# A change to a kernel

A Trainium2 kernel in Tile. Each change is traced through the code before it is run; then its result is given, and at the end why.

## The reference

~~~python
import math
import jax, jax.numpy as jnp
from jax import lax
import numpy as np
D_MODEL = 1024
BATCH = 1
SEQ = 1024
DEPTH = 2
CHUNK = 64
PAST_CHUNKS = 8
BAND = (PAST_CHUNKS + 1) * CHUNK
PAD = PAST_CHUNKS * CHUNK
N_LAYERS_A = DEPTH // 2
N_LAYERS_B = DEPTH - N_LAYERS_A
HEAD_DIM = 64
A_HEADS = D_MODEL // HEAD_DIM
A_WIDTH = A_HEADS * HEAD_DIM
MAX_REL = 128
B_HEADS = D_MODEL // (2 * HEAD_DIM)
B_WIDTH = B_HEADS * 2 * HEAD_DIM
ROT_DIM = HEAD_DIM // 4
ROPE_THETA = 500000.0
Q_BLOCK = 128
RMS_EPS = 1e-6
NEG_INF = -1e30
kernel_name = "yoco_chunked_relpos_diff_attention_trunk"
def rmsnorm(t, g):
    tf = t.astype(jnp.float32)
    y = tf * lax.rsqrt(jnp.mean(tf * tf, axis=-1, keepdims=True) + RMS_EPS)
    return (y * g.astype(jnp.float32)).astype(t.dtype)
def partial_rope(t, positions):
    half = ROT_DIM // 2
    inv_freq = jnp.power(jnp.float32(ROPE_THETA), -jnp.arange(half, dtype=jnp.float32) * 2.0 / ROT_DIM)
    ang = positions.astype(jnp.float32)[..., None] * inv_freq
    ang = ang.reshape(ang.shape[:2] + (1,) * (t.ndim - 3) + (half,))
    cos = jnp.cos(ang).astype(t.dtype)
    sin = jnp.sin(ang).astype(t.dtype)
    t1 = t[..., :half]
    t2 = t[..., half:ROT_DIM]
    return jnp.concatenate([t1 * cos - t2 * sin, t2 * cos + t1 * sin, t[..., ROT_DIM:]], axis=-1)
def chunk_band_attention(q, k, v, positions, rel_bias):
    B, S, H, dh = q.shape
    n_chunks = S // CHUNK
    scale = 1.0 / math.sqrt(dh)
    qt = q.transpose(0, 2, 1, 3).reshape(B, H, n_chunks, CHUNK, dh).transpose(2, 0, 1, 3, 4)
    kp = jnp.pad(k.transpose(0, 2, 1, 3), ((0, 0), (0, 0), (PAD, 0), (0, 0)))
    vp = jnp.pad(v.transpose(0, 2, 1, 3), ((0, 0), (0, 0), (PAD, 0), (0, 0)))
    posp = jnp.pad(positions, ((0, 0), (PAD, 0)))
    def one_chunk(args):
        qc, c = args
        start = c * CHUNK
        kb = lax.dynamic_slice_in_dim(kp, start, BAND, axis=2)
        vb = lax.dynamic_slice_in_dim(vp, start, BAND, axis=2)
        kpos = lax.dynamic_slice_in_dim(posp, start, BAND, axis=1)
        qpos = lax.dynamic_slice_in_dim(positions, start, CHUNK, axis=1)
        valid = (start + jnp.arange(BAND)) >= PAD
        rel = jnp.clip(qpos[:, :, None] - kpos[:, None, :], -MAX_REL, MAX_REL) + MAX_REL
        bias = jnp.take(rel_bias, rel, axis=1).transpose(1, 0, 2, 3)
        s = jnp.einsum('bhqd,bhkd->bhqk', qc, kb).astype(jnp.float32) * scale
        s = s + bias.astype(jnp.float32)
        s = jnp.where(valid[None, None, None, :], s, NEG_INF)
        p = jax.nn.softmax(s, axis=-1)
        return jnp.einsum('bhqk,bhkd->bhqd', p.astype(vb.dtype), vb)
    out = lax.map(one_chunk, (qt, jnp.arange(n_chunks)))
    return out.transpose(1, 0, 3, 2, 4).reshape(B, S, H * dh)
def diff_attention(q, k, v, lam):
    B, S, H, _, dh = q.shape
    n_blocks = S // Q_BLOCK
    scale = 1.0 / math.sqrt(dh)
    qb = q.transpose(0, 2, 3, 1, 4).reshape(B, H, 2, n_blocks, Q_BLOCK, dh).transpose(3, 0, 1, 2, 4, 5)
    kchunk = jnp.arange(S) // CHUNK
    def one_block(args):
        qblk, bi = args
        s = jnp.einsum('bhmqd,bhmkd->bhmqk', qblk, k).astype(jnp.float32) * scale
        qchunk = (bi * Q_BLOCK + jnp.arange(Q_BLOCK)) // CHUNK
        mask = kchunk[None, :] <= qchunk[:, None]
        s = jnp.where(mask[None, None, None], s, NEG_INF)
        p = jax.nn.softmax(s, axis=-1)
        a = p[:, :, 0] - lam * p[:, :, 1]
        return jnp.einsum('bhqk,bhkd->bhqd', a.astype(v.dtype), v)
    out = lax.map(one_block, (qb, jnp.arange(n_blocks)))
    return out.transpose(1, 0, 3, 2, 4).reshape(B, S, H, 2 * dh)
def setup_inputs(seed: int = 0) -> dict:
    key = jax.random.key(seed)
    ks = jax.random.split(key, 20)
    f32 = jnp.float32
    nrm = lambda k, shp, s: jax.random.normal(k, shp, f32) * s
    x = jax.random.normal(ks[0], (BATCH, SEQ, D_MODEL), f32)
    offset = jax.random.randint(ks[1], (BATCH, 1), 0, 64, dtype=jnp.int32) * CHUNK
    positions = (offset + jnp.arange(SEQ, dtype=jnp.int32)[None, :]).astype(jnp.int32)
    return {
        "x": x,
        "positions": positions,
        "a_norm_pre": 1.0 + nrm(ks[2], (N_LAYERS_A, D_MODEL), 0.01),
        "a_w_in": nrm(ks[3], (N_LAYERS_A, D_MODEL, 4 * A_WIDTH), D_MODEL ** -0.5),
        "a_rel_bias": nrm(ks[4], (N_LAYERS_A, A_HEADS, 2 * MAX_REL + 1), 0.5),
        "a_w_out": nrm(ks[5], (N_LAYERS_A, A_WIDTH, D_MODEL), A_WIDTH ** -0.5),
        "a_norm_post": 1.0 + nrm(ks[6], (N_LAYERS_A, D_MODEL), 0.01),
        "kv_norm": 1.0 + nrm(ks[7], (D_MODEL,), 0.01),
        "kv_w": nrm(ks[8], (D_MODEL, 2 * B_WIDTH), D_MODEL ** -0.5),
        "b_norm_pre": 1.0 + nrm(ks[9], (N_LAYERS_B, D_MODEL), 0.01),
        "b_w_in": nrm(ks[10], (N_LAYERS_B, D_MODEL, 2 * B_WIDTH), D_MODEL ** -0.5),
        "b_lambda_q1": nrm(ks[11], (N_LAYERS_B, HEAD_DIM), 0.1),
        "b_lambda_k1": nrm(ks[12], (N_LAYERS_B, HEAD_DIM), 0.1),
        "b_lambda_q2": nrm(ks[13], (N_LAYERS_B, HEAD_DIM), 0.1),
        "b_lambda_k2": nrm(ks[14], (N_LAYERS_B, HEAD_DIM), 0.1),
        "b_subln": 1.0 + nrm(ks[15], (N_LAYERS_B, 2 * HEAD_DIM), 0.01),
        "b_w_out": nrm(ks[16], (N_LAYERS_B, B_WIDTH, D_MODEL), B_WIDTH ** -0.5),
        "b_norm_post": 1.0 + nrm(ks[17], (N_LAYERS_B, D_MODEL), 0.01),
    }
def reference(x, positions, a_norm_pre, a_w_in, a_rel_bias, a_w_out, a_norm_post,
              kv_norm, kv_w, b_norm_pre, b_w_in, b_lambda_q1, b_lambda_k1,
              b_lambda_q2, b_lambda_k2, b_subln, b_w_out, b_norm_post):
    B, S, _ = x.shape
    h = x
    k_sh = None
    v_sh = None
    for layer in range(DEPTH):
        if layer < N_LAYERS_A:
            i = layer
            u = rmsnorm(h, a_norm_pre[i])
            proj = u @ a_w_in[i]
            q, k, v, g = jnp.split(proj, 4, axis=-1)
            q = q.reshape(B, S, A_HEADS, HEAD_DIM)
            k = k.reshape(B, S, A_HEADS, HEAD_DIM)
            v = v.reshape(B, S, A_HEADS, HEAD_DIM)
            o = chunk_band_attention(q, k, v, positions, a_rel_bias[i])
            y = (o * jax.nn.silu(g)) @ a_w_out[i]
            h = h + rmsnorm(y, a_norm_post[i])
            if layer == N_LAYERS_A - 1:
                kv = rmsnorm(h, kv_norm) @ kv_w
                ks_, vs_ = jnp.split(kv, 2, axis=-1)
                ks_ = partial_rope(ks_.reshape(B, S, B_HEADS, 2, HEAD_DIM), positions)
                k_sh = ks_.transpose(0, 2, 3, 1, 4)
                v_sh = vs_.reshape(B, S, B_HEADS, 2 * HEAD_DIM).transpose(0, 2, 1, 3)
        else:
            j = layer - N_LAYERS_A
            lam_init = 0.8 - 0.6 * math.exp(-0.3 * layer)
            lam = (jnp.exp(jnp.sum(b_lambda_q1[j].astype(jnp.float32) * b_lambda_k1[j].astype(jnp.float32)))
                   - jnp.exp(jnp.sum(b_lambda_q2[j].astype(jnp.float32) * b_lambda_k2[j].astype(jnp.float32)))
                   + lam_init)
            u = rmsnorm(h, b_norm_pre[j])
            proj = u @ b_w_in[j]
            q, g = jnp.split(proj, 2, axis=-1)
            q = partial_rope(q.reshape(B, S, B_HEADS, 2, HEAD_DIM), positions)
            o = diff_attention(q, k_sh, v_sh, lam)
            o = rmsnorm(o, b_subln[j]) * (1.0 - lam_init)
            y = (o.reshape(B, S, B_WIDTH) * jax.nn.silu(g)) @ b_w_out[j]
            h = h + rmsnorm(y, b_norm_post[j])
    return h
_drawn_inputs = setup_inputs
def setup_inputs(seed=0):
    import zlib
    import numpy as np
    out = dict(_drawn_inputs(seed))
    spreads = {}
    factors = {'a_norm_pre': 3.009,
     'a_norm_post': 5.557,
     'kv_norm': 7.52,
     'b_norm_pre': 7.511,
     'b_subln': 8.0,
     'b_norm_post': 8.0}
    for name, (base, spread) in spreads.items():
        noise = np.random.default_rng([zlib.crc32(name.encode()), seed]).standard_normal(out[name].shape)
        drawn = base * np.exp(spread * noise) if base else spread * noise
        out[name] = __import__('jax').numpy.asarray(drawn.astype(out[name].dtype))
    for name, factor in factors.items():
        out[name] = (out[name] * factor).astype(out[name].dtype)
    return out
~~~

## The kernel

This version passes the check below. Parts that the changes do not touch are left out, as marked.

~~~python
import heapq
import math
from collections import defaultdict
from contextlib import ExitStack
import concourse.bass as bass
import concourse.tile as tile
from concourse import mybir
from concourse.masks import make_identity
from concourse._compat import with_exitstack
F32 = mybir.dt.float32
F32R = mybir.dt.float32r
BF16 = mybir.dt.bfloat16
I32 = mybir.dt.int32
AF = mybir.ActivationFunctionType
ALU = mybir.AluOpType
AX = mybir.AxisListType
PSUM = bass.MemoryType.PSUM
DRAM = bass.MemoryType.DRAM
S = 1024
D = 1024
P = 128
NT = S // P
NC = D // P
AH = 16
NREL = 257
EPS = 1e-6
NEG = -1.0e30
BIG = 3.0e38
LAM_INIT = 0.8 - 0.6 * math.exp(-0.3 * 1)
INV2PI = 1.0 / (2.0 * math.pi)
RMAGIC = 12582912.0
def _split_two_pi(bits, n):
    out, rem = [], 2.0 * math.pi
    for k in range(n):
        e = math.floor(math.log2(abs(rem)))
        q = 2.0 ** (e - bits + 1)
        c = math.floor(rem / q) * q
        out.append(c)
        rem -= c
    out.append(rem)
    return out
TWO_PI_PARTS = _split_two_pi(11, 3)
def bcast_rows(ap, n):
    return ap.broadcast_to([P, n])
class Ticks:
    def __init__(self):
        self.pos = self.seq = 0
        self.pre = defaultdict(list)
        self.post = defaultdict(list)
        self.filler = None
    def at(self, t, fn):
        self.pre[max(t, self.pos)].append(fn)
    def after(self, t, fn, rank=1):
        self._put(max(t, self.pos), fn, rank)
    def later(self, k, fn, rank=1):
        self._put(self.pos + k, fn, rank)
    def _put(self, t, fn, rank):
        self.seq += 1
        heapq.heappush(self.post[t], (rank, self.seq, fn))
# ... lines 60 to 75 left out
    def run(self, n, per):
        for _ in range(n):
            self.tick(per)
    def drain(self, per):
        while self.tick(per):
            pass
@with_exitstack
def trunk(ctx, tc, x, positions, a_norm_pre, a_w_in, a_rel_rev, a_w_out, a_norm_post,
# ... lines 84 to 86 left out
    V, A, G, T = nc.vector, nc.scalar, nc.gpsimd, nc.tensor
    dma = nc.sync.dma_start
    adma = nc.scalar.dma_start
    K = Ticks()
    START = 5
    AV = 4
# ... lines 93 to 98 left out
    cp = ctx.enter_context(tc.tile_pool(name="const", bufs=1))
    mp = ctx.enter_context(tc.tile_pool(name="main", bufs=2))
    dp = ctx.enter_context(tc.tile_pool(name="scratch", bufs=1, space=DRAM))
    psS = ctx.enter_context(tc.tile_pool(name="psS", bufs=1, space=PSUM))
    psP = ctx.enter_context(tc.tile_pool(name="psP", bufs=2, space=PSUM))
    psT = ctx.enter_context(tc.tile_pool(name="psT", bufs=3, space=PSUM))
    psV = ctx.enter_context(tc.tile_pool(name="psV", bufs=1, space=PSUM))
    bias_t = [dp.tile([NT + 1, P, 640], F32, name=f"bias_t{h}") for h in range(AH)]
    rev = dp.tile([AH, 383], F32, name="rev")
    skew = [dp.tile([P * 383], F32, name=f"skew{h}") for h in range(AH)]
    otA = [dp.tile([D, 256], F32, name=f"otA{p}") for p in range(4)]
    otB = [dp.tile([D, 256], F32, name=f"otB{p}") for p in range(4)]
    hsc = [dp.tile([P, D], F32, name=f"hsc{t}") for t in range(NT)]
    trig = dp.tile([3, 8, S], F32, name="trig")
    wcut = [dp.tile([P, 2, D], F32, name=f"wcut{k}") for k in range(32)]
    R1 = cp.tile([P, 16, 1024], F32R, name="R1")
    R2 = cp.tile([P, 16, 1024], F32R, name="R2")
    ident = cp.tile([P, P], F32, name="ident")
    mhalf = cp.tile([P, 1], F32, name="mhalf")
    mone = cp.tile([P, 1], F32, name="mone")
    halfpi = cp.tile([P, 1], F32, name="halfpi")
    def st():
        return mp.tile([P, 1], F32, tag="st", name="st", bufs=20)
    def acc_tile():
        return psP.tile([P, 512], F32, tag="pp", name="acc")
    def tp_tile():
        return psT.tile([P, 512], F32, tag="tp", name="tp")
    def av_tile():
        return psV.tile([P, 512], F32, tag="av", name="av")
    def transpose(dst, src):
        T.transpose(dst, src, ident)
    def inverse(a):
        r = st()
        G.tensor_tensor(out=r, in0=a, in1=mone, op=ALU.pow)
        return r
    def rstd_of(sums, n):
        r = st()
        if len(sums) == 2:
            G.tensor_scalar(out=r, in0=sums[0], scalar1=sums[1], scalar2=1.0 / n, op0=ALU.add, op1=ALU.mult)
            G.tensor_scalar(out=r, in0=r, scalar1=1.0, scalar2=EPS, op0=ALU.mult, op1=ALU.add)
        else:
            G.tensor_scalar(out=r, in0=sums[0], scalar1=1.0 / n, scalar2=EPS, op0=ALU.mult, op1=ALU.add)
        G.tensor_tensor(out=r, in0=r, in1=mhalf, op=ALU.pow)
        return r
    def sumsq(src, dump):
        ss = st()
        A.activation(dump, src, AF.Square, accum_out=ss)
        return ss
    def hi_of(src, hi):
        A.copy(out=hi, in_=src)
    def lo_of(src, hi, lo):
        V.tensor_tensor(out=lo, in0=src, in1=hi.bitcast(F32), op=ALU.subtract)
    def w_tile(name):
        return mp.tile([P, NC, P], F32R, tag="w", name=name, bufs=6)
    def w_split(w):
        hi, lo = w_tile("whi"), w_tile("wlo")
        K.later(0, lambda: hi_of(w, hi), 2)
        K.later(1, lambda: lo_of(w, hi, lo), 2)
        return hi, lo
    class Weights:
        def __init__(self, specs):
            self.specs, self.raw, self.cut = specs, {}, {}
        def load(self, k, queue=adma):
            if k < len(self.specs) and k not in self.raw:
                view, n = self.specs[k]
                self.raw[k] = w_tile("wst").bitcast(F32)
                queue(out=self.raw[k], in_=view[n])
        def ready(self, k):
            return k in self.cut
        def split(self, k):
            self.load(k + 1)
            self.cut[k] = w_split(self.raw[k])
    class Prepared:
        def __init__(self, specs):
            self.specs, self.cut, self.begun = specs, {}, set()
        def prepare(self, k):
            view, n, gain = self.specs[k]
            w = mp.tile([P, D], F32, tag="h", name="w", bufs=4)
            w3 = w.rearrange("p (c n) -> p c n", n=P)
            adma(out=w3, in_=view[n])
            def cut():
                hi = mp.tile([P, D], F32, tag="h", name="wh", bufs=4)
                K.later(0, lambda: hi_of(w, hi.bitcast(F32R)))
                K.later(1, lambda: lo_of(w, hi.bitcast(F32R), w.bitcast(F32R)), 2)
                K.later(3, lambda: [dma(out=wcut[k][:, 0, :], in_=hi), dma(out=wcut[k][:, 1, :], in_=w)])
            def scaled(half):
                c = slice(half * 4, half * 4 + 4)
                G.tensor_tensor(out=w3[:, c, :], in0=w3[:, c, :],
                                in1=gain[:, c].unsqueeze(2).broadcast_to([P, 4, P]), op=ALU.mult)
            for half in range(2):
                K.later(6 + half, lambda half=half: scaled(half), 2)
            K.later(8, cut)
        def load(self, k, queue=adma):
            if k < len(self.specs) and k not in self.cut:
                self.cut[k] = w_tile("whi"), w_tile("wlo")
                for l in range(2):
                    queue(out=self.cut[k][l].bitcast(F32), in_=wcut[k][:, l, :].rearrange("p (c n) -> p c n", n=P))
        def ready(self, k):
            return k in self.begun
        def split(self, k):
            self.begun.add(k)
            self.load(k + 1)
    def mm_group(w, xT):
        hi, lo = w
        acc = acc_tile()
        for c in range(NC):
            T.matmul(acc, lhsT=hi[:, c, :], rhs=xT(0, c), start=(c == 0), stop=False)
            yield acc
            T.matmul(acc, lhsT=hi[:, c, :], rhs=xT(1, c), start=False, stop=False)
            yield acc
            T.matmul(acc, lhsT=lo[:, c, :], rhs=xT(0, c), start=False, stop=(c == NC - 1))
            yield acc
    ORDER = ((0, 0), (1, 0), (0, 1), (1, 1), (2, 0), (3, 0), (2, 1), (3, 1))
    def proj_stream(W, xT, done, slow, quarters=False):
        seq = [(u, kind, half) for u in range(8) for kind, half in ORDER]
        if quarters:
            yield from mm_quarters(W, xT(0), done)
        for n, (u, kind, half) in enumerate(seq):
            if quarters and n < 2:
                continue
            m = 0
            for acc in mm_group(W.cut[4 * u + kind], xT(half)):
                m += 1
                if m == 2 and n + 1 < len(seq):
# ... lines 223 to 225 left out
                if m == 24:
                    done(u, kind, half, acc)
                yield
                if n >= 61 and m % slow == 0:
                    yield
    def mm_quarters(W, xT, done):
        accs = [acc_tile(), acc_tile()]
        for part in range(2):
            cs = slice(part * 256, part * 256 + 256)
            for kind in range(2):
                hi, lo = W.cut[kind]
                m = 0
                for c in range(NC):
                    for w, l in ((hi, 0), (hi, 1), (lo, 0)):
                        T.matmul(accs[kind][:, cs], lhsT=w[:, c, :], rhs=xT(l, c)[:, cs],
                                 start=(m == 0), stop=(m == 23))
                        m += 1
# ... lines 243 to 246 left out
    pcol = cp.tile([P, 8], I32, name="pcol")
    p0 = cp.tile([P, 1], I32, name="p0")
    dma(out=pcol, in_=positions.rearrange("o (p j) -> p (o j)", j=8))
    adma(out=p0, in_=positions[:, 0:1].broadcast_to([P, 1]))
    rr = cp.tile([AH, 383], F32, name="rr")
    adma(out=rr[:, 127:383], in_=rel[:, 0:256])
    xts = {}
    def x_load(t):
        if t < 4:
            xts[t] = mp.tile([P, D], F32, tag="h", name="xt", bufs=4)
        elif t < 7:
            xts[t] = lp.tile([P, D], F32, tag="s", name="xt", bufs=4)
        else:
            xts[t] = lp.tile([P, D], F32, tag="bb", name="xt", bufs=3)
        dma(out=xts[t], in_=x2[t * P:(t + 1) * P, :])
    x_load(0)
    gbc = mp.tile([P, D], F32, tag="gbc", name="gbc", bufs=1)
    dma(out=gbc, in_=a_norm_pre.broadcast_to([P, D]))
    x_load(1)
    WA = Weights([(w_in_a, kc * NC + u) for u in range(8) for kc in (1, 0, 2, 3)])
# ... lines 267 to 276 left out
    def x_rstd(t):
        return rstd_of([sumsq(xts[t], R2[:, 10 + t % 2, :])], D)
    frame = cp.tile([P, 8], I32, name="frame")
    G.iota(frame, pattern=[[1, 8]], base=0, channel_multiplier=8)
    ph = cp.tile([P, 8], I32, name="ph")
    pl = cp.tile([P, 8], I32, name="pl")
    p0h = cp.tile([P, 2], I32, name="p0h")
    dh = cp.tile([P, 8], F32, name="dh")
    dl = cp.tile([P, 8], F32, name="dl")
    p0f = cp.tile([P, 2], F32, name="p0f")
    fr = cp.tile([P, 8], F32, name="fr")
    dev = cp.tile([P, 1], F32, name="dev")
    V.tensor_scalar(out=ph, in0=pcol, scalar1=16, scalar2=None, op0=ALU.arith_shift_right)
    V.tensor_scalar(out=pl, in0=pcol, scalar1=65535, scalar2=None, op0=ALU.bitwise_and)
    V.tensor_scalar(out=p0h[:, 0:1], in0=p0, scalar1=16, scalar2=None, op0=ALU.arith_shift_right)
    V.tensor_scalar(out=p0h[:, 1:2], in0=p0, scalar1=65535, scalar2=None, op0=ALU.bitwise_and)
    V.tensor_copy(out=p0f, in_=p0h)
    V.tensor_copy(out=fr, in_=frame)
    V.tensor_copy(out=dh, in_=ph)
    V.tensor_copy(out=dl, in_=pl)
    V.tensor_scalar(out=dh, in0=dh, scalar1=p0f[:, 0:1], scalar2=65536.0, op0=ALU.subtract, op1=ALU.mult)
    V.scalar_tensor_tensor(out=dl, in0=dl, scalar=p0f[:, 1:2], in1=fr, op0=ALU.subtract, op1=ALU.subtract)
    V.tensor_tensor(out=dl, in0=dl, in1=dh, op=ALU.add)
    V.tensor_tensor(out=dl, in0=dl, in1=dl, op=ALU.mult)
    V.tensor_reduce(out=dev, in_=dl, axis=AX.X, op=ALU.max)
    fps = tp_tile()
    transpose(fps[0:1, 0:P], dev)
    flf = cp.tile([1, 1], F32, name="flf")
    fli = cp.tile([1, 1], I32, name="fli")
    V.tensor_reduce(out=flf, in_=fps[0:1, 0:P], axis=AX.X, op=ALU.max)
    V.tensor_scalar(out=flf, in0=flf, scalar1=1.0, scalar2=None, op0=ALU.min)
    V.tensor_copy(out=fli, in_=flf)
    V.tensor_scalar(out=rr[:, 127:383], in0=rr[:, 127:383], scalar1=8.0, scalar2=None, op0=ALU.mult)
    V.tensor_copy(out=rr[:, 0:127], in_=rr[:, 127:128].broadcast_to([AH, 127]))
    dma(out=rev, in_=rr)
# ... lines 312 to 317 left out
    with tc.tile_pool(name="general", bufs=1) as gp, tc.If(flag > 0):
        general_bias(nc, tc, gp, positions, rel, bias_t)
    lp = ctx.enter_context(tc.tile_pool(name="late", bufs=2))
    lsum = cp.tile([P, 2], F32, name="lsum")
    nlam = cp.tile([P, 1], F32, name="nlam")
    sub = cp.tile([P, 1], F32, name="sub")
    kvg = cp.tile([P, NC], F32, name="kvg")
    bng = cp.tile([P, NC], F32, name="bng")
    fq = cp.tile([P, 1], F32, name="fq")
    cells = {}
    def small_loads():
        lt = lp.tile([P, 512], F32, tag="g", name="lt", bufs=2)
        cells["lv"] = lv = lt[:, 0:256].rearrange("p (k n) -> p k n", n=64)
        cells["lprod"] = lt[:, 256:384].rearrange("p (k n) -> p k n", n=64)
        for k, a in enumerate((lq1, lk1, lq2, lk2)):
            dma(out=lv[:, k, :], in_=a.broadcast_to([P, 64]))
        dma(out=sub, in_=b_subln.rearrange("o p -> p o"))
        dma(out=kvg, in_=kv_norm.rearrange("(c p) -> p c", p=P))
        dma(out=bng, in_=b_norm_pre[0].rearrange("(c p) -> p c", p=P))
        dma(out=fq, in_=rope_freq)
    def small_work():
        lv, lprod = cells["lv"], cells["lprod"]
        V.tensor_tensor(out=lprod, in0=lv[:, 0::2, :], in1=lv[:, 1::2, :], op=ALU.mult)
        V.tensor_reduce(out=lsum, in_=lprod, axis=AX.X, op=ALU.add)
        A.activation(lsum, lsum, AF.Exp)
        V.tensor_scalar(out=nlam, in0=lsum[:, 1:2], scalar1=lsum[:, 0:1], scalar2=-LAM_INIT,
                        op0=ALU.subtract, op1=ALU.add)
        V.tensor_scalar(out=sub, in0=sub, scalar1=0.5 * (1.0 - LAM_INIT), scalar2=None, op0=ALU.mult)
    def bias_skew(h):
        dma(out=skew[h].rearrange("(o p x) -> o p x", o=1, x=383),
            in_=rev[h:h + 1].unsqueeze(1).broadcast_to([1, P, 383]))
    def bias_build(h, k):
        def part1():
            b = mp.tile([P, D], F32, tag="h", name="b", bufs=4)
            dma(out=b[:, 384:640], in_=skew[h][127:127 + P * 382].rearrange("(p x) -> p x", x=382)[:, 0:256])
            K.later(7, lambda: part2(b))
        def part2(b):
            V.tensor_copy(out=b[:, 0:384], in_=b[:, 384:385].broadcast_to([P, 384]))
            V.memset(b[64:128, 0:64], NEG)
            V.memset(b[0:64, 576:640], NEG)
            dma(out=bias_t[h][NT], in_=b[:, 0:640])
        K.later(k, lambda: bias_skew(h))
        K.later(k + 4, part1)
    def uT_dst(R, t):
        half, k = t // 4, (t % 4) * P
        return lambda hl, cg: R[:, half * 8 + cg * 4:half * 8 + cg * 4 + 4, hl * 512 + k:hl * 512 + k + P]
    def uT(R):
        return lambda half: lambda hl, c: R[:, half * 8 + c, hl * 512:(hl + 1) * 512]
    def transposed(u, cg, dst, spare=False):
        pt = acc_tile() if spare else tp_tile()
        for k in range(4):
            c = cg * 4 + k
            transpose(pt[:, k * P:(k + 1) * P], u[:, c * P:(c + 1) * P])
        pv = pt.rearrange("p (c n) -> p c n", n=P)
        K.later(0, lambda: hi_of(pv, dst(0, cg)), 0)
        K.later(1, lambda: lo_of(pv, dst(0, cg), dst(1, cg)), 0)
    def norm_in(t, k):
        def b():
            xt = xts[t]
            r = x_rstd(t) if t not in xr else xr[t]
            K.later(1, lambda: V.scalar_tensor_tensor(out=xt, in0=xt, scalar=r, in1=gbc,
                                                      op0=ALU.mult, op1=ALU.mult), 0)
            for cg in range(2):
                K.at(K.pos + 2 + (t > 1) + cg, lambda cg=cg: transposed(xt, cg, uT_dst(R1, t)))
        K.after(k, b)
    def slots_of(R):
        def qq(half, head):
            return R[:, half * 8 + head, :].rearrange("p (l n) -> p l n", l=2)
        def ks(par):
            return R[:, par * 8 + 2:par * 8 + 4, :]
        def vv(par, half):
            return R[:, par * 8 + 4 + half, :].rearrange("p (b n) -> p b n", b=4)
        def pt(ring):
            ptc[0] += 1
            return R[:, ring[ptc[0] % len(ring)], :].rearrange("p (l n) -> p l n", l=2)
        return qq, ks, vv, pt
    qqA, ksA, vvA, ptA = slots_of(R2)
    qqB, ksB, vvB, ptB = slots_of(R1)
    ptc = [0]
    def halves(m):
        return slice(64 * m, 64 * m + 64), slice(64 - 64 * m, 128 - 64 * m)
    def split_q(src, qq, half, k):
        def lo():
            for m in range(2):
                r, o = halves(m)
                q = qq(half, m)
                lo_of(src[r, :], q[r, 0, :], q[r, 1, :])
                dma(out=q[o].bitcast(F32), in_=q[r].bitcast(F32))
        def hi():
            for m in range(2):
                r, o = halves(m)
                hi_of(src[r, :], qq(half, m)[r, 0, :])
        K.later(k, hi)
        K.later(k + 1, lo)
    def split_k(src, kt, k):
        def hi():
            for m in range(2):
                r, o = halves(m)
                hi_of(src[r, :], kt[r, m, :])
        def lo():
            for m in range(2):
                r, o = halves(m)
                lo_of(src[r, :], kt[r, m, :], kt[o, m, :])
        K.later(k, hi)
        K.later(k + 1, lo)
    def v_tokens(acc, view, hi, lo):
        vt = lp.tile([P, 512], F32, tag="px", name="vt", bufs=3)
        K.later(0, lambda: A.copy(out=vt, in_=acc))
        def tr():
            pt = tp_tile()
            for b in range(4):
                transpose(pt[:, b * P:(b + 1) * P], vt[:, b * P:(b + 1) * P])
            pv = view(pt)
            K.later(0, lambda: hi_of(pv, hi))
            K.later(1, lambda: lo_of(pv, hi, lo))
        K.at(K.pos + 2, tr)
    def gate(acc, gl):
        th = lp.tile([P, 512], F32, tag="px", name="th", bufs=3)
        g = lp.tile([P, 512], F32, tag="g", name="g", bufs=2)
        gl.append(g)
        K.later(0, lambda: A.activation(th, acc, AF.Tanh, scale=0.5))
        K.later(1, lambda: V.scalar_tensor_tensor(out=g, in0=th, scalar=1.0, in1=acc, op0=ALU.add, op1=ALU.mult))
    def store(dst, u, ot):
        dma(out=dst[u * P:(u + 1) * P, :], in_=ot)
        stored[dst.name] += 1
    gA = defaultdict(list)
    gB = defaultdict(list)
    def doneA(u, kind, half, acc):
        par = u % 2
        if kind == 0:
            split_k(acc, ksA(par)[:, :, half * 512:half * 512 + 512], 0)
        elif kind == 2:
            v = vvA(par, half).rearrange("p b (h l n) -> p b h l n", h=2, l=2)
            v_tokens(acc, lambda pt: pt.rearrange("p (b h n) -> p b h n", b=4, h=2),
                     v[:, :, :, 0, :], v[:, :, :, 1, :])
        elif kind == 1:
            split_q(acc, qqA, half, 0)
        else:
            gate(acc, gA[u])
    def qk(qq, ks, head, i, j0):
        sp = psS.tile([P, 1024], F32, tag="sp", name="sp")
        q = qq(i // 4, head)
        w = (i + 1 - j0) * P
        c0 = P if w == 5 * P else 0
        for a, b in ((c0, min(512, c0 + w)), (512, c0 + w)):
            for l in range(2):
                if a < b:
                    T.matmul(sp[:, a:b], lhsT=q[:, l, (i % 4) * P:(i % 4 + 1) * P],
                             rhs=ks[:, head, j0 * P + a - c0:j0 * P + b - c0],
                             start=(l == 0), stop=(l == 1))
        return sp[:, c0:c0 + w]
    def scores(sp, add, w):
        s = lp.tile([P, 1024], F32, tag="s", name="s", bufs=4)
        mx = st()
        V.tensor_tensor_reduce(out=s[:, 0:w], in0=sp, in1=add, op0=ALU.add,
                               op1=ALU.min, scale=-0.125, scalar=BIG, accum_out=mx)
        return s, mx
    def expo(s, mx, w):
        sums = st()
        A.activation(s[:, 0:w], s[:, 0:w], AF.Exp, bias=mx, scale=-1.0, accum_out=sums)
        return sums
    def attA(u, base):
        par = u % 2
        for sidx in range(8):
            pr, hh = sidx // 2, sidx % 2
            attA_pair(u, par, pr, hh, base + 6 * sidx)
    avs = {}
    def attA_pair(u, par, pr, hh, t0):
        i0, i1 = 2 * pr, 2 * pr + 1
        sm = {}
        def head(i, t):
            j0 = max(0, i - 4)
            w = (i + 1 - j0) * P
            cell = {}
            def load():
                bt = lp.tile([P, 1024], F32, tag="bb", name="bt", bufs=3)
                dma(out=bt[:, 640 - w:640],
                    in_=bias_t[2 * u + hh][bass.ds(flag * (i - NT) + NT, 1)]
                    .rearrange("o p c -> (o p) c")[:, 640 - w:640])
                cell["b"] = bt
            def mm():
                cell["sp"] = qk(qqA, ksA(par), hh, i, j0)
            def red():
                cell["s"], cell["mx"] = scores(cell["sp"], cell["b"][:, 640 - w:640], w)
                sm[i] = (cell["s"], j0)
            def ex():
                sums = expo(cell["s"], cell["mx"], w)
                r = inverse(sums)
                s = cell["s"]
                G.tensor_scalar(out=s[:, 0:w], in0=s[:, 0:w], scalar1=r, scalar2=0.5,
                                op0=ALU.mult, op1=ALU.mult)
# ... lines 509 to 526 left out
        def batch(b, grp, t):
            def tr():
                tp = tp_tile()
                col = 0
                for j, iis in grp:
                    for i in iis:
                        s, j0 = sm[i]
                        transpose(tp[:, col:col + P], s[:, (j - j0) * P:(j - j0 + 1) * P])
                        col += P
                pt = ptA((14, 15, 6, 7) if u < 7 else (15, 14))
                K.later(0, lambda: hi_of(tp[:, 0:col], pt[:, 0, 0:col]))
                K.later(1, lambda: lo_of(tp[:, 0:col], pt[:, 0, 0:col], pt[:, 1, 0:col]), 0)
                K.at(K.pos + (4 if u < 7 else 3), lambda: av(pt))
            def av(pt):
# ... lines 541 to 544 left out
                for n_, (j, iis) in enumerate(grp):
# ... lines 546 to 549 left out
                    for l in range(2):
                        T.matmul(acc[:, o0:o0 + n], lhsT=vvA(par, j // 4)[:, j % 4, hh * P:(hh + 1) * P],
                                 rhs=pt[:, l, col:col + n], start=(first and l == 0),
                                 stop=(last and l == 1))
                    col += n
# ... lines 555 to 557 left out
        def combine(acc):
            tt = lp.tile([P, 256], F32, tag="o", name="tt", bufs=3)
            ot = lp.tile([P, 256], F32, tag="o", name="ot", bufs=3)
            g = gA[u][pr // 2][:, (pr % 2) * 256:(pr % 2 + 1) * 256]
            def c1():
                A.copy(out=tt[0:64, :], in_=acc[64:128, 0:256])
                A.copy(out=tt[64:128, :], in_=acc[0:64, 256:512])
            def c2():
                V.tensor_tensor(out=ot[0:64, :], in0=acc[0:64, 0:256], in1=tt[0:64, :], op=ALU.add)
                V.tensor_tensor(out=ot[64:128, :], in0=acc[64:128, 256:512], in1=tt[64:128, :], op=ALU.add)
            def c3():
                G.tensor_tensor(out=ot, in0=ot, in1=g, op=ALU.mult)
                K.later(1, lambda: store(otA[pr], u, ot))
# ... lines 571 to 575 left out
    def wout(view, R, n, k):
        def chunks(c):
            cs = slice(n * 512, (n + 1) * 512)
            w = mp.tile([P, 2, 512], F32, tag="h", name="w", bufs=4)
            adma(out=w, in_=view[:, c:c + 2, cs])
            hi = R[:, n * 8 + c:n * 8 + c + 2, 0:512]
            lo = R[:, n * 8 + c:n * 8 + c + 2, 512:1024]
            K.later(4, lambda: hi_of(w, hi), 2)
            K.later(5, lambda: lo_of(w, hi, lo), 2)
        for c in range(0, NC, 2):
            K.after(k + (3, 2)[n] * (c // 2), lambda c=c: chunks(c))
    stored = defaultdict(int)
    class OutTiles:
        def __init__(self, src):
            self.src, self.raw, self.cut = src, {}, {}
        def load(self, t):
            if t < NT:
                src = self.src[t // 2]
                assert stored[src.name] == 8
                o = w_tile("oT").bitcast(F32)
                dma(out=o, in_=src.rearrange("(c p) n -> p c n", p=P)[:, :, (t % 2) * P:(t % 2 + 1) * P])
                self.raw[t] = o
        def split(self, t):
            o = self.raw[t]
            hi, lo = w_tile("ohi"), w_tile("olo")
            G.tensor_scalar(out=hi, in0=o, scalar1=1.0, scalar2=1.0, op0=ALU.mult, op1=ALU.mult)
            K.later(1, lambda: lo_of(o, hi, lo), 2)
            self.cut[t] = (hi, lo)
    OUT = [(0, 0), (1, 0), (0, 1), (1, 1)] + [(t, n) for t in range(2, NT) for n in range(2)]
    def out_stream(O, R, gpost, res, dst, more):
        ys, fin = {}, {}
        for gi, (t, n) in enumerate(OUT):
            hi, lo = O.cut[t]
            y = acc_tile()
            ys[t, n] = y
            m = 0
            for c in range(NC):
                for lhs, l in ((hi, 0), (hi, 1), (lo, 0)):
# ... lines 614 to 616 left out
                    if m == 2:
                        if gi + 1 < len(OUT) and OUT[gi + 1][0] not in O.cut:
                            O.split(OUT[gi + 1][0])
                        if n == 1:
                            h = mp.tile([P, D], F32, tag="h", name="hres", bufs=4)
# ... lines 622 to 630 left out
    def scaled(y, g):
        yg = lp.tile([P, 512], F32, tag="px", name="yg", bufs=3)
        dump = lp.tile([P, 512], F32, tag="px", name="dump", bufs=3)
        ss = sumsq(y, dump)
        V.tensor_tensor(out=yg, in0=y, in1=g, op=ALU.mult)
        return yg, ss
    def finish(t, first, second, h, dst, more):
        def a():
            r = rstd_of([first[1], second[1]], D)
            def b(n):
                cs = slice(n * 512, (n + 1) * 512)
                V.scalar_tensor_tensor(out=h[:, cs], in0=(first, second)[n][0], scalar=r, in1=h[:, cs],
                                       op0=ALU.mult, op1=ALU.add)
                dma(out=dst[:, cs], in_=h[:, cs])
            K.later(1, lambda: [b(0), b(1)], 0)
            if more is not None:
                K.later(2 if t == NT - 1 else 5, lambda: more(t, h))
        K.later(0, a)
    def trig_tables(step):
        tmp = lp.tile([P, 512], F32, tag="mask", name="tmp", bufs=1)
# ... lines 651 to 653 left out
        def ts(o, i, s1, s2, op0, op1=None):
            return lambda: V.tensor_scalar(out=o, in0=i, scalar1=s1, scalar2=s2, op0=op0,
                                           **({} if op1 is None else {"op1": op1}))
        def madd(m, c):
            return lambda: V.scalar_tensor_tensor(out=ang, in0=m, scalar=-c, in1=ang, op0=ALU.mult, op1=ALU.add)
        def put(k, t):
            dma(out=trig[k].rearrange("f (c n) -> (f c) n", c=16), in_=t)
        todo = [lambda: V.tensor_copy(out=ang, in_=ang.bitcast(I32)), ts(ang, ang, fq, None, ALU.mult)]
        for rnd in range(2):
            todo.append(ts(n, ang, INV2PI, RMAGIC, ALU.mult, ALU.add))
            todo.append(ts(n, n, -RMAGIC, None, ALU.add))
            if rnd == 0:
                todo.append(ts(na, n, 1.0 / 512.0, RMAGIC, ALU.mult, ALU.add))
                todo.append(ts(na, na, -RMAGIC, 512.0, ALU.add, ALU.mult))
                todo.append(lambda: V.tensor_tensor(out=n, in0=n, in1=na, op=ALU.subtract))
            for c in TWO_PI_PARTS:
                if rnd == 0:
                    todo.append(madd(na, c))
                todo.append(madd(n, c))
        todo.append(ts(ang, ang, math.pi, -math.pi, ALU.min, ALU.max))
        todo.append(ts(n, ang, -1.0, None, ALU.mult))
        todo.append(lambda: V.tensor_tensor(out=n, in0=n, in1=ang, op=ALU.min))
# ... lines 676 to 679 left out
        todo.append(ts(na, ang, -1.0, None, ALU.mult))
        todo.append(lambda: put(2, na))
        for k, f in enumerate(todo):
            K.later(6 + step * k, f, 2)
    rot = {}
    def layer_b_tiles():
        for k, nm in enumerate(("cos", "sin")):
            rot[nm] = lp.tile([P, S], F32, tag="bb", name=nm, bufs=3)
            G.memset(rot[nm], 1.0 - k)
            for m in (0, 8, 64, 72):
                dma(out=rot[nm][m:m + 8, :], in_=trig[0 if k == 0 else 1 + (m % 64 == 0)])
        rot["mask"] = mask = lp.tile([P, S], BF16, tag="mask", name="mask", bufs=1)
        G.memset(mask, 0.0)
        G.memset(mask[0:64, S - 64:S], NEG)
        for k in range(2):
            rot[k] = lp.tile([P, 512], F32, tag=f"sw{k}", name=f"sw{k}", bufs=1)
            G.memset(rot[k], 0.0)
    swc = [0]
    def rope(acc, half, first, then):
        cs = slice(half * 512, (half + 1) * 512)
        xs = lp.tile([P, 512], F32, tag="px", name="xs", bufs=3)
        xc = lp.tile([P, 512], F32, tag="px", name="xc", bufs=3)
        w = rot[swc[0] % 2]
        swc[0] += 1
        def a():
            A.copy(out=xs, in_=acc)
            for m in (0, 64):
                dma(out=w[m:m + 8, :], in_=xs[m + 8:m + 16, :])
                dma(out=w[m + 8:m + 16, :], in_=xs[m:m + 8, :])
        K.later(0, a)
        K.later(0, lambda: V.tensor_tensor(out=xc, in0=acc, in1=rot["cos"][:, cs], op=ALU.mult), 2)
        k = 5 if first else 6
        K.later(3, lambda: G.tensor_tensor(out=w, in0=w, in1=rot["sin"][:, cs], op=ALU.mult))
        K.later(k, lambda: V.tensor_tensor(out=xc, in0=xc, in1=w, op=ALU.add))
        then(xc, k + 1)
    def doneB(u, kind, half, acc):
        par = u % 2
        if kind == 0:
            rope(acc, half, u == 0, lambda xs, k: split_k(xs, ksB(par)[:, :, half * 512:half * 512 + 512], k))
        elif kind == 2:
            v = vvB(par, half).rearrange("p b (l n) -> p b l n", l=2)
            v_tokens(acc, lambda pt: pt.rearrange("p (b n) -> p b n", b=4), v[:, :, 0, :], v[:, :, 1, :])
        elif kind == 1:
            rope(acc, half, u == 0, lambda xs, k: split_q(xs, qqB, half, k))
        else:
            gate(acc, gB[u])
    def attB(u, base):
        par = u % 2
        for i in range(NT):
            attB_block(u, par, i, base + 6 * i + (max(0, 1 - i) if u == 0 else 0))
    def attB_block(u, par, i, t0):
        w = (i + 1) * P
        cell = {}
        def part(m, t):
            def mm():
                cell["sp"] = qk(qqB, ksB(par), m, i, 0)
            def red():
                cell[m] = scores(cell["sp"], rot["mask"][:, S - w:S], w)
            def ex():
                cell[m, "sum"] = expo(*cell[m], w)
            K.at(t, mm)
            K.after(t, red, 0)
            K.after(t + 1, ex, 1)
        def norm():
            cell["r0"] = inverse(cell[0, "sum"])
        def mix():
            s0, s1 = cell[0][0], cell[1][0]
            cell["nc"] = st()
            r1 = st()
            V.reciprocal(out=r1, in_=cell[1, "sum"])
            V.tensor_scalar(out=cell["nc"], in0=cell[0, "sum"], scalar1=r1, scalar2=nlam,
                            op0=ALU.mult, op1=ALU.mult)
            V.scalar_tensor_tensor(out=s0[:, 0:w], in0=s1[:, 0:w], scalar=cell["nc"], in1=s0[:, 0:w],
                                   op0=ALU.mult, op1=ALU.add)
        part(0, t0)
        part(1, t0 + 3)
        K.after(t0 + 5, norm)
        K.after(t0 + 6, mix, 1)
        nbat = (i + 4) // 4
        def batch(b, t):
            j0 = 4 * b
            nb = min(4, i + 1 - j0)
            def tr():
                tp = tp_tile()
                s0 = cell[0][0]
                for k in range(nb):
                    transpose(tp[:, k * P:(k + 1) * P], s0[:, (j0 + k) * P:(j0 + k + 1) * P])
                pt = ptB((14, 15, 6, 7))
                K.later(0, lambda: hi_of(tp[:, 0:nb * P], pt[:, 0, 0:nb * P]))
                K.later(1, lambda: lo_of(tp[:, 0:nb * P], pt[:, 0, 0:nb * P], pt[:, 1, 0:nb * P]), 0)
                K.at(K.pos + 4, lambda: av(pt))
            def av(pt):
                if b == 0:
                    if i % 2 == 0:
                        avs[0] = av_tile()
                acc = avs[0][:, (i % 2) * 256:(i % 2) * 256 + 256]
                for k in range(nb):
                    for l in range(2):
                        n = 256 - l * P
                        T.matmul(acc[:, 0:n], lhsT=pt[:, l, k * P:(k + 1) * P], rhs=vvB(par, b)[:, k, 0:n],
                                 start=(j0 + k == 0 and l == 0), stop=(j0 + k == i and l == 1))
                if b == nbat - 1:
                    close(acc)
            K.at(t, tr)
        def close(acc):
            tt = lp.tile([P, 256], F32, tag="o", name="tt", bufs=3)
            r0 = cell["r0"]
            def c2():
                V.scalar_tensor_tensor(out=tt[:, 0:P], in0=acc[:, 0:P], scalar=r0, in1=tt[:, 0:P],
                                       op0=ALU.mult, op1=ALU.add)
            def c3():
                cell["r"] = rstd_of([sumsq(tt[:, 0:P], tt[:, P:256])], P)
            def c4():
                V.tensor_scalar(out=tt[:, P:256], in0=tt[:, 0:P], scalar1=cell["r"], scalar2=None, op0=ALU.mult)
            def c5():
                if i % 2 == 0:
                    avs["o"] = tp_tile()
                transpose(avs["o"][:, (i % 2) * P:(i % 2 + 1) * P], tt[:, P:256])
                if i % 2 == 1:
                    K.later(0, c6)
            def c6():
                pr = i // 2
                ot = lp.tile([P, 256], F32, tag="o", name="ot", bufs=3)
                V.scalar_tensor_tensor(out=ot, in0=avs["o"][:, 0:256], scalar=sub,
                                       in1=gB[u][pr // 2][:, (pr % 2) * 256:(pr % 2 + 1) * 256],
                                       op0=ALU.mult, op1=ALU.mult)
                store(otB[pr], u, ot)
# ... lines 807 to 814 left out
    def load_gpost(src):
        g = mp.tile([P, D], F32, tag="gbc", name="gbc", bufs=1)
        dma(out=g, in_=src.broadcast_to([P, D]))
        gpost[0] = g
    def next_norm(t, h):
        z = mp.tile([P, D], F32, tag="h", name="z", bufs=4)
        r = rstd_of([sumsq(h, z)], D)
        K.later(1, lambda: A.activation(z, h, AF.Copy, scale=r))
        for cg in range(2):
            K.at(K.pos + (6 + cg if t == NT - 1 else 8 + 2 * cg), lambda cg=cg: transposed(z, cg, uT_dst(R2, t)))
    WB = Prepared([(w, off + u, gn) for u in range(8)
                   for w, off, gn in ((w_kv, 0, kvg), (w_in_b, 0, bng), (w_kv, NC, kvg), (w_in_b, NC, bng))])
    OA, OB = OutTiles(otA), OutTiles(otB)
    def tile_of(ap):
        return lambda t: ap[t * P:(t + 1) * P, :]
    FILL = 4
# ... lines 831 to 833 left out
    def program():
        yield from proj_stream(WA, uT(R1), doneA, 3, True)
        yield from out_stream(OA, R1, gpost, tile_of(x2), lambda t: hsc[t], next_norm)
        yield from proj_stream(WB, uT(R2), doneB, 2)
        yield from out_stream(OB, R2, gpost, lambda t: hsc[t], tile_of(o2), None)
    for t in range(4, NT):
        x_load(t)
    for t in range(4):
        norm_in(t, (0, 1, 2, 4)[t])
    K.after(1, lambda: WA.split(0))
    K.after(4, lambda: [WA.load(2, dma), WA.split(1)])
    for t in range(4, 8):
        norm_in(t, START + (1, 3, 5, 7)[t - 4])
    for h in range(AH):
        K.after(START + (1 if h < 2 else 48 * (h // 2) + 8 * (h % 2) - 12), lambda h=h: bias_build(h, 0))
    for u in range(8):
        attA(u, START + 48 * u + 24)
        attB(u, start_b + 48 * u + 24)
    K.after(START + 14, small_loads)
    K.after(START + 28, small_work)
    K.after(START + 60, lambda: trig_tables(2))
    K.after(START + 40, lambda: load_gpost(a_norm_post))
    K.after(start_b + 40, lambda: load_gpost(b_norm_post))
    for k in range(32):
        K.after(START + 30 + 21 * k // 2, lambda k=k: WB.prepare(k))
    K.after(start_b - 14, lambda: WB.load(0))
    K.after(start_b - 6, layer_b_tiles)
    K.after(start_b - 11, lambda: WB.split(0))
    for O, w, R, t0, lead in ((OA, w_out_a, R1, out_a, 6), (OB, w_out_b, R2, out_b, 7)):
        wout(w, R, 0, t0 - 19)
        wout(w, R, 1, t0 - 2)
        K.after(t0 - lead, lambda O=O: O.load(0))
        K.after(t0 - lead + 1, lambda O=O: O.load(1))
        K.after(t0 - 3, lambda O=O: O.split(0))
    K.run(START, 0)
    K.filler = program()
    K.drain(FILL)
    K.run(20, 0)
def general_bias(nc, tc, gp, positions, rel, bias_t):
    V = nc.vector
    dma = nc.sync.dma_start
    kk = gp.tile([P, S], I32, name="kk")
    k2 = gp.tile([P, S], I32, name="k2")
    kh = gp.tile([P, S], F32, name="kh")
    kl = gp.tile([P, S], F32, name="kl")
    qi = gp.tile([P, 24], I32, name="qi")
    pq = gp.tile([P, 16], F32, name="pq")
    idx = gp.tile([P, 640], F32, name="idx")
    msk = gp.tile([P, 640], F32, name="msk")
    acc = gp.tile([P, 4, 640], F32, name="acc")
    tab = gp.tile([P, 4, NREL], F32, name="tab")
    cnt = gp.tile([P, 1], F32, name="cnt")
    dma(out=kk, in_=positions.broadcast_to([P, S]))
    V.tensor_scalar(out=k2, in0=kk, scalar1=16, scalar2=None, op0=ALU.arith_shift_right)
    V.tensor_copy(out=kh, in_=k2)
    V.tensor_scalar(out=k2, in0=kk, scalar1=65535, scalar2=None, op0=ALU.bitwise_and)
    V.tensor_copy(out=kl, in_=k2)
    dma(out=qi[:, 0:8], in_=positions.rearrange("o (i p) -> p (o i)", p=P))
    V.tensor_scalar(out=qi[:, 8:16], in0=qi[:, 0:8], scalar1=16, scalar2=None, op0=ALU.arith_shift_right)
    V.tensor_scalar(out=qi[:, 16:24], in0=qi[:, 0:8], scalar1=65535, scalar2=None, op0=ALU.bitwise_and)
    V.tensor_copy(out=pq, in_=qi[:, 8:24])
    for hg in range(0, AH, 4):
        dma(out=tab, in_=rel[hg:hg + 4, :].unsqueeze(0).broadcast_to([P, 4, NREL]))
        for i in range(NT):
# ... lines 898 to 902 left out
            V.scalar_tensor_tensor(out=ix, in0=kl[:, k0:k0 + n], scalar=pq[:, 8 + i:9 + i], in1=ix,
                                   op0=ALU.subtract, op1=ALU.add)
            V.tensor_scalar(out=ix, in0=ix, scalar1=128.0, scalar2=-128.0, op0=ALU.min, op1=ALU.max)
            V.tensor_scalar(out=ix, in0=ix, scalar1=128.0, scalar2=None, op0=ALU.add)
            V.memset(acc[:, :, c0:640], 0.0)
            V.memset(cnt, 0.0)
            with tc.For_i(0, NREL, 1) as t:
                V.tensor_scalar(out=mk, in0=ix, scalar1=cnt, scalar2=8.0, op0=ALU.is_equal, op1=ALU.mult)
                V.tensor_scalar(out=cnt, in0=cnt, scalar1=1.0, scalar2=None, op0=ALU.add)
                for h in range(4):
                    V.scalar_tensor_tensor(out=acc[:, h, c0:640], in0=mk, scalar=tab[:, h, bass.ds(t, 1)],
                                           in1=acc[:, h, c0:640], op0=ALU.mult, op1=ALU.add)
            for h in range(4):
                if i >= 4:
# ... lines 917 to 919 left out
_INS = ["x", "positions", "a_norm_pre", "a_w_in", "a_rel_bias", "a_w_out", "a_norm_post",
        "kv_norm", "kv_w", "b_norm_pre", "b_w_in", "b_lambda_q1", "b_lambda_k1",
        "b_lambda_q2", "b_lambda_k2", "b_subln", "b_w_out", "b_norm_post"]
def _rope_constants():
    import numpy as np
    inv = np.power(np.float32(500000.0), -np.arange(8, dtype=np.float32) * np.float32(2.0) / np.float32(16)).astype(np.float32)
    return np.repeat(inv, 16).reshape(P, 1)
def kernel(**inputs):
# ... lines 928 to 932 left out
    def add(name, a):
        a = np.ascontiguousarray(a)
        arrays[f"in_{name}_dram"] = a
        args.append(nc.dram_tensor(f"in_{name}_dram", a.shape, mybir.dt.from_np(a.dtype), kind="ExternalInput").ap())
    for name in _INS:
# ... lines 938 to 940 left out
        if name in ("a_w_in", "kv_w", "b_w_in"):
            a = a.reshape(NC, P, -1, P).transpose(2, 1, 0, 3)
        add(name, a)
    add("rope_freq", _rope_constants())
    args.append(nc.dram_tensor("out_0_dram", (1, S, D), F32, kind="ExternalOutput").ap())
    with tile.TileContext(nc) as tc:
# ... lines 947 to 950 left out
~~~

## The check

Each version is built for the chip and then run in the instruction-level simulator with its race detector on. The run must end, and the outputs must be finite and agree with the reference within bounds. A version can fail by a data race, a semaphore race, a deadlock, NaN or inf, wrong values, a read of memory that it has not written, or a refusal by the build. The simulator fills memory that was never written with NaN and refuses most reads of bytes that still belong to an earlier tile. Tile gives a tile its slot at its first write; tiles of one tag take their slots in the order in which the code first writes them, while other ready work may be reordered; a deadlock over slots is found when the kernel is built.

## Change 1, to the kernel above

~~~diff
--- before.py
+++ after.py
@@ -152,8 +152,10 @@
         return mp.tile([P, NC, P], F32R, tag="w", name=name, bufs=6)
     def w_split(w):
         hi, lo = w_tile("whi"), w_tile("wlo")
-        K.later(0, lambda: hi_of(w, hi), 2)
-        K.later(1, lambda: lo_of(w, hi, lo), 2)
+        for k in range(2):
+            c = slice(k * 4, k * 4 + 4)
+            K.later(k, lambda c=c: hi_of(w[:, c, :], hi[:, c, :]), 2)
+            K.later(k + 1, lambda c=c: lo_of(w[:, c, :], hi[:, c, :], lo[:, c, :]), 2)
         return hi, lo
     class Weights:
         def __init__(self, specs):
@@ -178,9 +180,11 @@
             adma(out=w3, in_=view[n])
             def cut():
                 hi = mp.tile([P, D], F32, tag="h", name="wh", bufs=4)
-                K.later(0, lambda: hi_of(w, hi.bitcast(F32R)))
-                K.later(1, lambda: lo_of(w, hi.bitcast(F32R), w.bitcast(F32R)), 2)
-                K.later(3, lambda: [dma(out=wcut[k][:, 0, :], in_=hi), dma(out=wcut[k][:, 1, :], in_=w)])
+                for j in range(2):
+                    c = slice(j * 512, j * 512 + 512)
+                    K.later(j, lambda c=c: hi_of(w[:, c], hi[:, c].bitcast(F32R)), 2)
+                    K.later(j + 1, lambda c=c: lo_of(w[:, c], hi[:, c].bitcast(F32R), w[:, c].bitcast(F32R)), 2)
+                K.later(4, lambda: [dma(out=wcut[k][:, 0, :], in_=hi), dma(out=wcut[k][:, 1, :], in_=w)])
             def scaled(half):
                 c = slice(half * 4, half * 4 + 4)
                 G.tensor_tensor(out=w3[:, c, :], in0=w3[:, c, :],
@@ -350,7 +354,7 @@
         def part1():
             b = mp.tile([P, D], F32, tag="h", name="b", bufs=4)
             dma(out=b[:, 384:640], in_=skew[h][127:127 + P * 382].rearrange("(p x) -> p x", x=382)[:, 0:256])
-            K.later(7, lambda: part2(b))
+            K.later(4 if h < 2 else 7, lambda: part2(b))
         def part2(b):
             V.tensor_copy(out=b[:, 0:384], in_=b[:, 384:385].broadcast_to([P, 384]))
             V.memset(b[64:128, 0:64], NEG)
@@ -695,10 +699,9 @@
             rot[k] = lp.tile([P, 512], F32, tag=f"sw{k}", name=f"sw{k}", bufs=1)
             G.memset(rot[k], 0.0)
     swc = [0]
-    def rope(acc, half, first, then):
+    def rope(acc, half, then):
         cs = slice(half * 512, (half + 1) * 512)
         xs = lp.tile([P, 512], F32, tag="px", name="xs", bufs=3)
-        xc = lp.tile([P, 512], F32, tag="px", name="xc", bufs=3)
         w = rot[swc[0] % 2]
         swc[0] += 1
         def a():
@@ -707,26 +710,25 @@
                 dma(out=w[m:m + 8, :], in_=xs[m + 8:m + 16, :])
                 dma(out=w[m + 8:m + 16, :], in_=xs[m:m + 8, :])
         K.later(0, a)
-        K.later(0, lambda: V.tensor_tensor(out=xc, in0=acc, in1=rot["cos"][:, cs], op=ALU.mult), 2)
-        k = 5 if first else 6
+        K.later(2, lambda: G.tensor_tensor(out=xs, in0=xs, in1=rot["cos"][:, cs], op=ALU.mult))
         K.later(3, lambda: G.tensor_tensor(out=w, in0=w, in1=rot["sin"][:, cs], op=ALU.mult))
-        K.later(k, lambda: V.tensor_tensor(out=xc, in0=xc, in1=w, op=ALU.add))
-        then(xc, k + 1)
+        K.later(6, lambda: V.tensor_tensor(out=xs, in0=xs, in1=w, op=ALU.add))
+        then(xs, 6 + 1)
     def doneB(u, kind, half, acc):
         par = u % 2
         if kind == 0:
-            rope(acc, half, u == 0, lambda xs, k: split_k(xs, ksB(par)[:, :, half * 512:half * 512 + 512], k))
+            rope(acc, half, lambda xs, k: split_k(xs, ksB(par)[:, :, half * 512:half * 512 + 512], k))
         elif kind == 2:
             v = vvB(par, half).rearrange("p b (l n) -> p b l n", l=2)
             v_tokens(acc, lambda pt: pt.rearrange("p (b n) -> p b n", b=4), v[:, :, 0, :], v[:, :, 1, :])
         elif kind == 1:
-            rope(acc, half, u == 0, lambda xs, k: split_q(xs, qqB, half, k))
+            rope(acc, half, lambda xs, k: split_q(xs, qqB, half, k))
         else:
             gate(acc, gB[u])
     def attB(u, base):
         par = u % 2
         for i in range(NT):
-            attB_block(u, par, i, base + 6 * i + (max(0, 1 - i) if u == 0 else 0))
+            attB_block(u, par, i, base + 6 * i + (max(0, 2 - i) if u == 0 else 0))
     def attB_block(u, par, i, t0):
         w = (i + 1) * P
         cell = {}
@@ -857,7 +859,7 @@
     for k in range(32):
         K.after(START + 30 + 21 * k // 2, lambda k=k: WB.prepare(k))
     K.after(start_b - 14, lambda: WB.load(0))
-    K.after(start_b - 6, layer_b_tiles)
+    K.after(start_b - 40, layer_b_tiles)
     K.after(start_b - 11, lambda: WB.split(0))
     for O, w, R, t0, lead in ((OA, w_out_a, R1, out_a, 6), (OB, w_out_b, R2, out_b, 7)):
         wout(w, R, 0, t0 - 19)
~~~

### Trace

1. Hunks in the diff's order.
 - `w_split`: the hi and lo of a [128, 8, 128] `w` tile become two halves (chunks 0:4, 4:8), with hi at ticks 0 and 1 and lo at 1 and 2.
 - `Prepared.cut`: the same split by 512 columns on two `h` tiles; the `wcut` stores move from tick 3 to tick 4.
 - `bias_build`: `part2` comes 4 ticks after `part1` for heads 0 and 1, instead of 7.
 - `rope`: `xc` is gone. `xs` (tag `px`) is multiplied in place by cos on GpSimd, the sum comes at 6 and the split at 7, for every u.
 - `doneB`: the calls lose one argument.
 - `attB`: for u == 0, block 0 shifts by 2 and block 1 by 1.
 - `layer_b_tiles`: from `start_b - 6` to `start_b - 40` (tags `bb`, `mask`, `sw0`, `sw1`).

2. `w_split`: does any lambda catch the wrong slice? `lambda c=c` binds it, and the loop's `k` is not used inside a lambda. Tick 0 has hi[0:4]; tick 1 has lo[0:4] and hi[4:8]; tick 2 has lo[4:8]. Each lo follows its own hi. The two pieces cover all 8 chunks, and the operands are the same SBUF tiles on ScalarE and VectorE. `hi.bitcast(F32)` on a slice already occurs for R slices, as in `lo_of(pv, dst(0, cg), dst(1, cg))`.

3. Is lo complete before a matmul names it? `WA.split(0)` at tick 1 ends at tick 3, and the filler starts at tick 5. `WA.split(1)` at tick 4 ends at tick 6. In `mm_quarters`, kind 0 of part 0 issues its 24 matmuls before kind 1, in about ticks 5 to 7. Its yield lines are left out, but `K.drain(FILL)` sets the pace. Later splits hang on m == 2 of the preceding group (the call itself is left out), which leaves about 6 ticks for 3.

4. Tag `w` has 6 slots. First writes run raw0, raw1, hi0, lo0, raw2, hi1, lo1. The seventh needs raw0, whose last read is lo[4:8] at tick 3; lo1 is first written at tick 5. In the middle, at the fourth group of a u, hi1, lo1, raw2, raw3, hi2, lo2 are live, six in all, with hi0 and lo0 last read in the third group. The raw tile lives one tick more, and the next `w` allocation is a group away. No slot cycle arises.

5. `Prepared.cut`: is w overwritten before its hi is taken? lo writes `w[:, c]` only over the half whose hi came a tick earlier, and the other hi reads the other half. `scaled(0)` and `scaled(1)` run at 6 and 7, `cut` at 8, and the last lo at 10. The stores come at 12, so they see finished bytes. The store lambda's `k` is still the argument of `prepare`, since the loop variable is `j`.

6. Tag `h`, 4 slots, with w and wh held one tick longer. Prepares start at START+30, 40, 51, ..., 355. Let p be one prepare's start. From p+10 to p+12, w, wh and the next w are live, three tiles. One `b` may join: for h ≥ 2 it lives from offset 4 to 11 and the pair's second begins at 12. The sum is four. A late case: prepare 28 at 324 ends at 336, prepare 29 starts at 334, and the last `b` starts at 336; four again. The last prepare ends at START+367. `wout` begins at `t0 - 19`; the constants are left out, but 1536 yields plus 24 slow yields at 4 a tick give about 390 ticks, hence about START+371.

7. Heads 0 and 1 of the bias: `part1` at START+5 (tick 10), `part2` now at 14. Does `part2` read `b` before its load lands? Tile's dependency tracking orders the DMA and the copy, so a sooner issue only stalls VectorE. The x tiles in tag `h` have their last transposes at tick 8 (norm_in(3): 4+2+1+1), before `b` is first written. `bias_t[h][NT]` is stored earlier than before, so its readers stay behind it.

8. `rope`: does the in-place multiply damage the swap? `a` at tick 0 writes `xs` from `acc` and issues the four DMAs that read `xs`; the multiply is traced at tick 2. Tile orders that write after those DMA reads. GpSimd touches `xs`, cos, `w` and sin, all SBUF; the Trainium skill says only that GpSimd cannot touch PSUM, and `acc` is now read by ScalarE alone. The old product read `acc` directly; `xs` is an F32 copy, so the value is the same. The add at 6 follows both multiplies, and `split_k`/`split_q` read `xs` at 7 and 8.

9. Tag `px`, 3 slots: groups end near ticks 5, 11, 17, 23 from the stream's start, and each `xs` lives 8 ticks. `vt` enters near 29 with the (1,1) `xs` live to 31. Two at a time, fewer than with `xc`. The two `w` tiles alternate, so each has about 12 ticks between uses.

10. Is q ready for block 0 at u == 0? (1,0) ends near tick 11, so lo and its cross-half DMA are traced at 19. Block 0's `qk` comes at 24 + 2 = 26. K half 0 is written by 13 and K half 1 by 25, while block 4 reads at 48. If the stream starts later than `start_b`, the same lag holds for u ≥ 1, which already has the split at 7 and 8 with `qk` at 24; u == 0 now has two ticks more.

11. Do the shifted blocks crowd one another? `qk` times from the base are 2, 5, 7, 10, 12, 15. Each `sp` is reduced in its own tick before the next `qk`, so the one-slot `sp` turns over. Tag `s`: the fifth tile is at 12, ten ticks after block 0 began; mix reads at t0+6 and block 0 has one transpose batch. The batch offset is left out. `av`: blocks 0 and 1 share a tile, five ticks apart as before; block 2 follows block 1 by five instead of six, still in order.

12. `layer_b_tiles` at `start_b - 40`: do cos and sin take `bb` slots that attA still needs? attA's last pair begins at START+360+42 = START+402. Layer A's output needs 384 matmuls, 96 ticks, after about START+390, so `start_b` is near START+486 and the move lands near START+446. The last `bt` reads are over. `trig_tables` starts at START+60 with step 2 and some 35 to 40 steps, so the three `trig` stores and its `mask`-tag tile are long done. The cos and sin row loads follow their memsets in the same tile.

13. Forecast: nothing traced fails. The riskiest new access is the in-place `G.tensor_tensor(out=xs, in0=xs, ...)`, against the DMA reads of `xs`; the earlier trace position of `dma(out=w[m:m + 8, :], in_=xs[m + 8:m + 16, :])`, with Tile's ordering, closes it. A slot cycle behind the left-out batch offsets is the remaining doubt. A pass is expected.

Verdict before the run: it passes the check (chance of passing: 87 in 100).

### Result

The version passed the check. It also gave the right result on a Trainium2 chip.

## Why change 1 passed

A near version produced NaN or inf:

~~~text
NonfiniteError: wcut0_125 has 131072 nan elements, 100%
~~~

From that version to this one:

~~~diff
--- before.py
+++ after.py
@@ -181,8 +181,8 @@
             def cut():
                 hi = mp.tile([P, D], F32, tag="h", name="wh", bufs=4)
-                for k in range(2):
-                    c = slice(k * 512, k * 512 + 512)
-                    K.later(k, lambda c=c: hi_of(w[:, c], hi[:, c].bitcast(F32R)), 2)
-                    K.later(k + 1, lambda c=c: lo_of(w[:, c], hi[:, c].bitcast(F32R), w[:, c].bitcast(F32R)), 2)
+                for j in range(2):
+                    c = slice(j * 512, j * 512 + 512)
+                    K.later(j, lambda c=c: hi_of(w[:, c], hi[:, c].bitcast(F32R)), 2)
+                    K.later(j + 1, lambda c=c: lo_of(w[:, c], hi[:, c].bitcast(F32R), w[:, c].bitcast(F32R)), 2)
                 K.later(4, lambda: [dma(out=wcut[k][:, 0, :], in_=hi), dma(out=wcut[k][:, 1, :], in_=w)])
             def scaled(half):
~~~

The case turns on Python scoping, and the rule is Python's own. A name assigned anywhere in a function is local to that function, and a lambda reads the value when it runs.

The place where it could break is the delayed store `K.later(4, lambda: [dma(out=wcut[k][:, 0, :], in_=hi), dma(out=wcut[k][:, 1, :], in_=w)])`. Its `k` must be the argument of `prepare`. The line `for j in range(2):` keeps it so, and `c=c` binds each slice.

In the near version `for k in range(2):` makes `k` a local of `cut`. It holds 1 by the time the store runs, so all 32 prepares write `wcut[1]` and nothing writes `wcut[0]`. `WB.load(0)` then reads `wcut[k][:, l, :]` with k = 0.

The message fits: one `l` slice is 128 × 1024 = 131072 elements, all of them NaN in `wcut0_125`. The simulator fills unwritten memory with NaN. The message names the tensor but not the read; `WB.load(0)` is the likely one. On a chip the near version (not run there) would use stale DRAM contents for every weight but number 1, since `wcut[2]` to `wcut[31]` are not written either, and `wcut[1]` would hold a weight that another prepare stored.

The trace in hindsight. The forecast was right. Step 5 decided it: "still the argument of `prepare`, since the loop variable is `j`".

Step 8 is false in "says only that GpSimd cannot touch PSUM": the Trainium skill's GPSIMD page also states the SBUF interfaces shared with VectorE and that consecutive Pool instructions do not order the Q7 cores.

Step 12's "some 35 to 40 steps" is a guess: the printed lines add 26, the rest are left out. Steps 3, 6, 11 and 12 rest partly on left-out yields, constants or batch offsets. The pass settles the slot-cycle doubt of step 13, and the chip run gave the right result.

To carry over. When a loop is added inside a nested function whose delayed lambda uses an outer name, check that the loop variable does not rebind that name, and that each slice is bound as a default argument.
